# A change to a kernel

A Trainium2 kernel in raw Bass for eight cores. Each change is traced through the code before it is run; then its result is given, and at the end why.

## The inputs

From the reference program:

~~~python
D_MODEL = 1024
BATCH = 8
SEQ = 2048
DEPTH = 2
N_MIXERS = 4
GROUP_WIDTH = D_MODEL // N_MIXERS
D_MIX = N_MIXERS * GROUP_WIDTH
CONV_WIDTH = 31
POOL_WINDOWS = (2, 4, 8, 16)
POOL_GROUP = GROUP_WIDTH // len(POOL_WINDOWS)
SGU_HEADS = 4
SGU_HEAD_DIM = GROUP_WIDTH // SGU_HEADS
SGU_CHUNK = 128
ATT_HEADS = 4
HEAD_DIM = GROUP_WIDTH // ATT_HEADS
KV_DIM = HEAD_DIM
ROPE_DIM = HEAD_DIM // 4
ROPE_THETA = 500000.0
CMP_BLOCK = 32
CMP_STRIDE = 16
SLC_BLOCK = 64
N_SELECT = 8
N_LOCAL = 2
WINDOW = 512
Q_BLOCK = 128
N_BRANCH = 3
D_FF = 4 * D_MODEL
NORM_EPS = 1e-6
NEG_INF = -1e30
FORCE_SCORE = 1e9
IN_WIDTHS = (GROUP_WIDTH, GROUP_WIDTH, GROUP_WIDTH, GROUP_WIDTH, GROUP_WIDTH, ATT_HEADS * HEAD_DIM, KV_DIM, KV_DIM, KV_DIM, KV_DIM, KV_DIM, KV_DIM, ATT_HEADS * N_BRANCH)
D_IN = 5 * GROUP_WIDTH + ATT_HEADS * HEAD_DIM + 6 * KV_DIM + ATT_HEADS * N_BRANCH
def setup_inputs(seed: int = 0) -> dict:
    key = jax.random.key(seed)
    keys = iter(jax.random.split(key, 32))
    f32 = jnp.float32
    L = DEPTH
    def nrm(shape, scale):
        return jax.random.normal(next(keys), shape, f32) * scale
    def gain(shape):
        return 1.0 + nrm(shape, 0.05)
    x = jax.random.normal(next(keys), (BATCH, SEQ, D_MODEL), f32)
    positions = jnp.arange(SEQ, dtype=jnp.int32)[None, :] + jax.random.randint(next(keys), (BATCH, 1), 0, 4096, dtype=jnp.int32)
    return {
        'x': x,
        'positions': positions,
        'pre_mix_norm': gain((L, D_MODEL)),
        'post_mix_norm': gain((L, D_MODEL)),
        'pre_ffn_norm': gain((L, D_MODEL)),
        'post_ffn_norm': gain((L, D_MODEL)),
        'w_in': nrm((L, D_MODEL, D_IN), D_MODEL ** -0.5),
        'conv_w': nrm((L, CONV_WIDTH, GROUP_WIDTH), CONV_WIDTH ** -0.5),
        'conv_b': nrm((L, GROUP_WIDTH), 0.02),
        'conv_ln_g': gain((L, GROUP_WIDTH)),
        'conv_ln_b': nrm((L, GROUP_WIDTH), 0.02),
        'pool_w': nrm((L, len(POOL_WINDOWS), POOL_GROUP, POOL_GROUP), POOL_GROUP ** -0.5),
        'pool_scale': 1.0 + nrm((L, GROUP_WIDTH), 0.1),
        'sgu_ln_g': gain((L, GROUP_WIDTH)),
        'sgu_ln_b': nrm((L, GROUP_WIDTH), 0.02),
        'sgu_w': nrm((L, SGU_HEADS, SGU_CHUNK, SGU_CHUNK), SGU_CHUNK ** -0.5),
        'sgu_b': 1.0 + nrm((L, SGU_HEADS, SGU_CHUNK), 0.05),
        'cmp_k_pe': nrm((L, CMP_BLOCK, KV_DIM), 0.1),
        'cmp_k_w1': nrm((L, CMP_BLOCK * KV_DIM, KV_DIM), (CMP_BLOCK * KV_DIM) ** -0.5),
        'cmp_k_w2': nrm((L, KV_DIM, KV_DIM), KV_DIM ** -0.5),
        'cmp_v_pe': nrm((L, CMP_BLOCK, KV_DIM), 0.1),
        'cmp_v_w1': nrm((L, CMP_BLOCK * KV_DIM, KV_DIM), (CMP_BLOCK * KV_DIM) ** -0.5),
        'cmp_v_w2': nrm((L, KV_DIM, KV_DIM), KV_DIM ** -0.5),
        'w_out': nrm((L, D_MIX, D_MODEL), D_MIX ** -0.5),
        'ffn_w1': nrm((L, D_MODEL, D_FF), D_MODEL ** -0.5),
        'ffn_w2': nrm((L, D_FF, D_MODEL), D_FF ** -0.5),
    }
~~~

## The kernel

This version passes the check below. Parts that the changes do not touch are left out, as marked.

~~~python
import math
import numpy as np
from contextlib import ExitStack
import concourse.bass as bass
import concourse.mybir as mybir
from concourse.bass_utils import run_bass_kernel_spmd
F32 = mybir.dt.float32
BF16 = mybir.dt.bfloat16
I32 = mybir.dt.int32
AF = mybir.ActivationFunctionType
ALU = mybir.AluOpType
AX = mybir.AxisListType
S = 2048
D = 1024
NG = 4
DIN = 1932
DFF = 4096
L = 2
NU = L * NG
# ... lines 20 to 24 left out
class Signal:
# ... lines 26 to 30 left out
    def inc(self, *event):
        self.count += self.by
        self.values[event] = self.count
        return self.sem, self.by
    def at(self, *event):
        return self.sem, self.values.get(event, self.by)
    def last(self):
        return self.sem, self.count
# ... lines 39 to 42 left out
    def wait_ge(self, sem, value):
        if self.seen.get(id(sem), 0) < value:
            self.seen[id(sem)] = value
            self.engine.wait_ge(sem, value)
def merged(*threads):
    heads = [[next(t), t] for t in threads]
    while heads:
        head = min(heads, key=lambda h: h[0])
        try:
            head[0] = next(head[1])
        except StopIteration:
            heads.remove(head)
# ... lines 55 to 83 left out
PARAM_SHAPES = {
    "p_cols": [128, L * 18], "post": [L, 2, D], "chan": [L, 1280],
    "w_a": [L, 2, 128, 4 * 384], "w_b": [L, 2, 128, 4 * 396], "w_feat": [L, 5, 128, 2048],
    "conv_pk": [L, 128, 4096], "pool_wd": [L, 128, 256], "sgu_wT": [L, 128, 512], "sgu_b": [L, 512],
    "cmp_pe": [128, L, 32], "cmp_w1": [L, 128, 2048], "cmp_w2": [128, L, 64],
    "w_out": [L, 4, 128, 2048], "ffn_w1": [L, 16, 128, 2048], "ffn_w2": [L, 16, 128, 2048],
# ... lines 90 to 97 left out
NWS = 7
# ... lines 99 to 114 left out
FIRST = [sum(len(STEPS[v % NG]) for v in range(u)) for u in range(NU + 1)]
# ... lines 116 to 140 left out
def mixer_plan(u):
# ... lines 142 to 150 left out
    for n in range(ns + LAG):
# ... lines 152 to 156 left out
        if 0 < u < NU - 1 and n - 1 in N1_SQ or u and n == CONV_AT[2]:
# ... lines 158 to 173 left out
MIX = [mixer_plan(u) for u in range(NU)]
FFN = Plan([(None, 4.0)] + [(("w1", n), 1.73) for n in range(32)] + [(("w2", n), 0.865) for n in range(64)])
# ... lines 176 to 181 left out
            return t0 + (t1 - t0) * (p - p0) / (p1 - p0)
def mt(u, name, k, after=0):
    p = MIX[u].end[name, k] if after else MIX[u].begin[name, k]
    return (joined(p) if u == 1 else u - 0.12 + p) + 1e-4 * after
def nt(u, k, after=0):
    return mt(u - 1, "s", k, after)
def ft(v, name, k, after=0):
    b, e = (v + 1 if v else 0.88), v + 2
    return b + (e - b) * FFN.end[name, k] + 1e-4 * after if after else b + (e - b) * FFN.begin[name, k]
def xt(v, k):
    return v + 2.055 + 0.02 * k if v < NU - 1 else ft(v, "w2", 60 + k, 3)
def fp(v, name, k, share):
    return ft(v, name, k) + share * (ft(v, name, k, 1) - ft(v, name, k))
def build_program(tables):
    nc = bass.Bass("TRN2", target_bir_lowering=False, dynamic_dma_scratch_size=4096)
    def din(name, shape, dt=F32):
        return nc.dram_tensor(name, list(shape), dt, kind="ExternalInput").ap()
    x_d = din("x", [S, D])
    pos_d = din("positions", [128, 17], I32)
    P = {n: din(n, s) for n, s in PARAM_SHAPES.items()}
    C = {n: din(n, s) for n, s in CONST_SHAPES.items()}
# ... lines 203 to 208 stand in the diff
        def signal(name, by=1):
            return Signal(st.enter_context(nc.semaphore(name)), tables.setdefault(name, {}), by)
        def dma_signal(name):
            return signal(name, 16)
        ps = st.enter_context(nc.psum_tensor("ps", [128, 8, 512], F32))
        psb = ps[:].rearrange("p b n -> p (b n)").bitcast(BF16).rearrange("p (b n) -> p b n", b=8)
        xm = sb("xm", [128, 4, D])
        xf = sb("xf", [128, 4, D])
        hT = sb("hT", [128, 8, 512], BF16)
        hT2 = sb("hT2", [128, 8, 512], BF16)
        hn = sb("hn", [128, 4, D], BF16)
        fT = sb("fT", [128, 32, 512], BF16)
        ws = sb("ws", [128, NWS, 2048], BF16)
        wm = sb("wm", [128, NWM, 2048], BF16)
        yb = sb("yb", [128, 4, 512])
        wpk = sb("wpk", [128, 8, 8, 64], BF16)
        RG = sb("RG", [128, 8 * 270], BF16)
        gT = sb("gT", [128, 2, 544], BF16)
        kslc = sb("kslc", [128, S], BF16)
        kwin = sb("kwin", [128, S], BF16)
        vaug = sb("vaug", [128, 16, 2, 65], BF16)
# ... lines 230 to 247 left out
        peT = sb("peT", [128, L, 32], BF16)
        w2kv = sb("w2kv", [128, L, 64], BF16)
        cols = sb("cols", [128, L, 18])
# ... lines 251 to 294 left out
            return tmpA[:, k // 2, 256 * (k % 2):256 * (k % 2) + 256]
        def ffn_in(u):
            return (hT[:].rearrange("p c t -> p (c t)") if u else fTflat[:, 24 * 512:32 * 512]).rearrange("p (i d) -> p i d", i=4)
        def head_bank(u):
            return 4 if u == 1 else 0
        def conv_bank(u):
            return 0 if u else 4
        otmp = RG[:, 1024:2048].bitcast(F32).rearrange("p (h t d) -> p h t d", h=2, t=4)
        y2 = fT[:, 20:28, :].rearrange("p n t -> p (n t)").bitcast(F32).rearrange("p (i c) -> p i c", i=4)
        r2 = fT[:, 28:32, :].rearrange("p n t -> p (n t)").bitcast(F32).rearrange("p (i c) -> p i c", i=2)
        cosT, sinT, nsinT = trig[:, 0], trig[:, 1], trig[:, 2]
        invwin, invcnt = invp[:, 0:2], invp[:, 2:34].rearrange("p (c t) -> p c t", c=2)
        sgub = kwin[96:97, 0:512]
        sgub4 = sgub.rearrange("p (h t) -> p h t", h=4)
        const_in = dma_signal("const_in")
        pos_in = dma_signal("pos_in")
        ident_in = dma_signal("ident_in")
        mask_in = dma_signal("mask_in")
        param_in = dma_signal("param_in")
        wpk_in = dma_signal("wpk_in")
        bc_in = dma_signal("bc_in")
        post_in = [dma_signal(f"post_in{n}") for n in range(2)]
# ... lines 317 to 322 stand in the diff
        x2_out = [dma_signal(f"x2_out{n}") for n in range(4)]
        gcopy = [dma_signal(f"gcopy{ch}") for ch in range(2)]
        gcopy_p = [dma_signal(f"gcopy_p{ch}") for ch in range(2)]
        gcopy_a = [dma_signal(f"gcopy_a{ch}") for ch in range(2)]
        pe_hn = signal("pe_hn")
        pe_tok = signal("pe_tok")
        pe_feat = signal("pe_feat")
        pe_qk = signal("pe_qk")
        pe_cmp = signal("pe_cmp")
        pe_cq = signal("pe_cq")
        pe_cp = signal("pe_cp")
        pe_conv = signal("pe_conv")
        pe_ct = signal("pe_ct")
        pe_pool = signal("pe_pool")
        pe_sgu = signal("pe_sgu")
        pe_sel = signal("pe_sel")
        pe_s = signal("pe_s")
        pe_pv = signal("pe_pv")
        pe_ot = signal("pe_ot")
        pe_out = signal("pe_out")
        pe_w1 = signal("pe_w1")
        pe_w2 = signal("pe_w2")
# ... lines 345 to 391 left out
        def second(v):
            if v < NU - 1:
                return [divmod(n, 4) for n in range(64)]
            return [divmod(n, 4) for n in range(36)] + [(j, ti) for ti in range(4) for j in range(9, 16)]
        T, A, V, G_ = nc.tensor, nc.scalar, nc.vector, nc.gpsimd
        def rows(u, i):
            t0 = (4 * (u % NG) + i) * 128
            return slice(t0, t0 + 128)
        def early(u, k):
            return u == 0 and k >= 4
        def turn(u, k):
            return NPIECE * u + k - (10 if u else 0)
        def piece(u, k):
            if early(u, k):
                return fTflat[:, 2048 * ((k - 4) % 6):2048 * ((k - 4) % 6 + 1)]
            return wm[:, turn(u, k) % NWM, :]
        def piece_in(u, k):
            return fm_in[(k - 4) % 6] if early(u, k) else wm_in[turn(u, k) % NWM]
        def user(u, k):
            if early(u, k):
                return (0, k - 6) if k >= 10 else None
            n = turn(u, k) - NWM
# ... lines 414 to 419 stand in the diff
        def wait_copy(q, u, ch):
            q.wait_ge(*dve_feat.at(u, 2 * ch + 1))
            if u:
                q.wait_ge(*pe_conv.at(u - 1, 1))
                q.wait_ge(*pe_ot.at(u - 1))
        def sync_program():
            q = Queue(nc.sync)
            dma = nc.sync.dma_start
            def load_x(u, i, what):
                if what == "n1":
                    if u == 1:
                        q.wait_ge(*dve_hn.at(0, "mix", i))
                    elif u:
                        q.wait_ge(*x1_out[i].at(u - 2))
                        q.wait_ge(*dve_hn.at(u - 2, "ffn", i))
                elif u < NU - 1:
                    q.wait_ge(*dve_hn.at(u + 1, "mix", i))
                else:
                    q.wait_ge(*x1_out[i].at(u - 1))
                if u >= NG:
                    q.wait_ge(*x2_out[i].at(u - NG))
                src = x_d if u < NG else x2_d
                dma(out=xm[:, i, :], in_=src[rows(u, i), :]).then_inc(*xm_in[i].inc(what, u))
            def mixer():
                yield -1.0
                dma(out=posi[:], in_=pos_d).then_inc(*pos_in.inc())
# ... lines 446 to 450 left out
                for u in range(NU):
                    g = u % NG
                    for ch in range(2):
                        yield mt(u, "feat", 2 * ch + 1, 3)
                        wait_copy(q, u, ch)
                        for s in range(4):
                            for b in range(2):
                                dma(out=G[32 * s:32 * s + 32, 4 * ch + b, :], in_=gP[32 * b:32 * b + 32, ch, s % 2, s // 2:s // 2 + 270]).then_inc(*gcopy[ch].inc(u))
                    if u == 0:
                        dma(out=bc[:].rearrange("p a c -> p (a c)"), in_=P["chan"][0].partition_broadcast(128)).then_inc(*bc_in.inc(0))
                    if 0 < u < NU - 1:
# ... lines 462 to 464 left out
                    if u == 0:
                        yield mt(u, "s", 0)
                        for w in range(2):
                            dma(out=gpost[:, w, :], in_=P["post"][0, w].partition_broadcast(128)).then_inc(*post_in[w].inc(0))
                    if u == NG - 1:
# ... lines 470 to 472 left out
                        dma(out=bc[:].rearrange("p a c -> p (a c)"), in_=P["chan"][1].partition_broadcast(128)).then_inc(*bc_in.inc(1))
# ... lines 474 to 476 left out
                    if u:
                        yield from tail(u)
                    if u == NG - 1:
                        dma(out=gpost[:, 0, :], in_=P["post"][1, 0].partition_broadcast(128)).then_inc(*post_in[0].inc(1))
            def tail(u):
                for i in range(4):
                    yield mt(u, "out", 2 * i + 1, 6)
                    q.wait_ge(*dve_x.at(u, i))
                    dma(out=x1_d[u // NG, rows(u, i), :], in_=xm[:, i, :]).then_inc(*x1_out[i].inc(u))
            def feed():
                for v in range(NU):
                    for i in range(4):
                        yield ft(v, "w2", 8 + 4 * i)
                        if v:
                            q.wait_ge(*x2_out[i].at(v - 1))
                        q.wait_ge(*x1_out[i].at(v))
                        dma(out=xf[:, i, :], in_=x1_d[v // NG, rows(v, i), :]).then_inc(*xf_in[i].inc(v))
            def finish():
                for v in range(NU):
                    for i in range(4):
                        yield xt(v, i) + 1e-3
                        q.wait_ge(*dve_x2.at(v, i))
                        dst = x2_d if v < NG else out_d
# ... lines 500 to 506 stand in the diff
        def pool_program():
            q = Queue(nc.gpsimd)
            dma = nc.gpsimd.dma_start
            def load_wm(u, k):
                l = u // NG
                if user(u, k) is not None:
                    uu, kk = user(u, k)
                    name, j = PIECES[kk]
                    if name in ("A1", "A", "B1", "B"):
                        q.wait_ge(*pe_tok.at(uu, name, j))
                    elif name == "feat":
                        q.wait_ge(*pe_feat.at(uu, j))
                    elif name == "hid":
                        q.wait_ge(*pe_cmp.at(uu, "hid"))
                    else:
                        q.wait_ge(*pe_out.at(uu, j))
                slot = piece(u, k)
                if k < 2:
                    t = dma(out=slot[:, 0:1536], in_=P["w_a"][l, k])
                elif k < 4:
                    t = dma(out=slot[:, 0:1584], in_=P["w_b"][l, k - 2])
                elif k < 8:
                    t = dma(out=slot, in_=P["w_feat"][l, k - 4])
                elif k < 9:
                    t = dma(out=slot[:, 0:1024], in_=P["w_feat"][l, 4, :, 0:1024])
                elif k < 10:
                    t = dma(out=slot, in_=P["cmp_w1"][l])
                else:
                    t = dma(out=slot, in_=P["w_out"][l, k - 10])
                t.then_inc(*piece_in(u, k).inc(u, k))
            def wm_time(u, k):
# ... lines 538 to 543 left out
                uu, kk = user(u, k)
                return mt(uu, *PIECES[kk], 1)
            def layer(l):
                dma(out=wpk[:].rearrange("p g a m -> p (g a m)"), in_=P["conv_pk"][l]).then_inc(*wpk_in.inc())
                dma(out=poolw[:].rearrange("p c m -> p (c m)"), in_=P["pool_wd"][l]).then_inc(*wpk_in.inc())
                dma(out=sguwT[:].rearrange("p h t -> p (h t)"), in_=P["sgu_wT"][l]).then_inc(*wpk_in.inc())
                dma(out=sgub, in_=P["sgu_b"][l:l + 1]).then_inc(*wpk_in.inc(l))
# ... lines 551 to 554 left out
            def newton(x, y, t, name, steps=(0, 1, 2)):
                for k in steps:
                    if k:
                        q.wait_ge(*pool_step.last())
                    G_.tensor_tensor(t, y, y, op=ALU.mult).then_inc(*pool_step.inc())
                    q.wait_ge(*pool_step.last())
                    G_.tensor_tensor(t, t, x, op=ALU.mult).then_inc(*pool_step.inc())
                    q.wait_ge(*pool_step.last())
                    G_.tensor_scalar(t, t, -0.5, 1.5, op0=ALU.mult, op1=ALU.add).then_inc(*pool_step.inc())
                    q.wait_ge(*pool_step.last())
                    G_.tensor_tensor(y, y, t, op=ALU.mult).then_inc(*(pool_step.inc() if k < 2 else pool_ln.inc(*name)))
            def mixer():
                yield -1.0
                dma(out=identb[:], in_=C["c_ident"]).then_inc(*ident_in.inc())
                q.wait_ge(*xm_in[0].at("n1", 0))
                for k in range(NWM):
                    load_wm(0, k)
                for k in range(4, 10):
                    load_wm(0, k)
                q.wait_ge(*dve_const.at("zeros"))
                dma(out=kslc[64:96, :], in_=C["c_ebig"]).then_inc(*mask_in.inc())
                dma(out=vcmp[:, 64:97], in_=C["c_overlap"]).then_inc(*mask_in.inc())
                dma(out=tri[:].rearrange("p a t -> p (a t)"), in_=C["c_tri"]).then_inc(*mask_in.inc())
                dma(out=selB[:].rearrange("p i j -> p (i j)"), in_=C["c_sel"]).then_inc(*mask_in.inc("all"))
                dma(out=peT[:].rearrange("p l k -> p (l k)"), in_=P["cmp_pe"].rearrange("p l k -> p (l k)")).then_inc(*param_in.inc())
                dma(out=w2kv[:], in_=P["cmp_w2"]).then_inc(*param_in.inc("all"))
                layer(0)
                yield from together(*[work(u) for u in range(NU)])
            def work(u):
# ... lines 584 to 589 left out
                if u < NU - 1:
# ... lines 591 to 595 left out
                for what, k, t in sorted(todo, key=lambda e: e[2]):
# ... lines 597 to 599 left out
                    elif what == "copy":
                        wait_copy(q, u, k)
                        for s in range(4):
                            for b in range(2, 4):
                                dma(out=G[32 * s:32 * s + 32, 4 * k + b, :], in_=gP[32 * b:32 * b + 32, k, s % 2, s // 2:s // 2 + 270]).then_inc(*gcopy_p[k].inc(u))
                    elif what == "wpk":
                        q.wait_ge(*pe_conv.at(u - 1, 1))
                        q.wait_ge(*pe_sgu.at(u - 1, 1))
                        layer(1)
                    elif what == "sguw":
                        mask_gating(k)
                    elif what == "v":
                        q.wait_ge(*dve_bn.at(u, "v"))
                        newton(bns[:, :, 7], nv[:, 0], nv[:, 1], (u, "v"))
                    elif what == "conv":
                        q.wait_ge(*dve_conv.at(u, "seed"))
                        newton(bnc[:, :, 7], nc_[:, 0], nc_[:, 1], (u, "conv"))
                    elif what == "n1":
                        q.wait_ge(*dve_bn.at(u + 1, "n1"))
                        newton(ssm[:, 0, :], nx[:, 0], nx[:, 1], (u + 1, "n1"))
                    else:
                        pt = PT[0:32 * g + 32, k, :]
                        q.wait_ge(*act_pc.at(u, k))
# ... lines 623 to 641 stand in the diff
                for v in range(NU - 1):
                    yield ft(v, "w2", 63, 6)
                    q.wait_ge(*dve_bn.at(v, "f"))
                    newton(nf[:, 2], nf[:, 0], nf[:, 1], (v, "f"))
            merged(mixer(), feed(), finish())
        def pe_program():
            q = Queue(nc.tensor)
            def wait_wm(u, k):
                q.wait_ge(*piece_in(u, k).at(u, k))
            def head(u):
                l, g = divmod(u, NG)
                b0 = head_bank(u)
                qr = rotated(u)[1]
                for i in range(4):
                    yield mt(u, "hT", i)
                    if u == 0:
                        q.wait_ge(*ident_in.at())
                    elif u == 1:
                        q.wait_ge(*act_pool.at(0, 1))
                        q.wait_ge(*dve_sgu.at(0, 1))
                    else:
                        q.wait_ge(*dve_hT.at(u - 1, "ffn"))
# ... lines 664 to 718 left out
            def compress(u):
                l, g = divmod(u, NG)
# ... lines 721 to 750 left out
                t.then_inc(*pe_cmp.inc(u, "w2"))
# ... lines 752 to 770 left out
            def convolve(u):
                l, g = divmod(u, NG)
# ... lines 773 to 815 left out
            def attend(u):
                l, g = divmod(u, NG)
# ... lines 818 to 837 left out
                def values(n):
# ... lines 839 to 847 left out
                    last = n + 2 >= len(steps) or steps[n + 2][0:2] != (br, hp)
                    for qt in range(qlo, qhi + 1):
                        c0 = (qt - 4 * g) * 65
                        t = T.matmul(ps[:, 2 + h % 2, c0:c0 + 65], lhsT=PT[:, N % NPT, (qt - qlo) * 128:(qt - qlo + 1) * 128],
                                     rhs=vaug[:, kt, br, :], start=(first and qt == qlo), stop=(last and qt == qhi))
# ... lines 853 to 861 left out
            def tail(u):
                l, g = divmod(u, NG)
# ... lines 864 to 878 left out
                for n in range(8):
                    yield mt(u, "out", n)
                    i, dh = divmod(n, 2)
# ... lines 882 to 900 left out
                    t.then_inc(*pe_hn.inc(u, "ffn", i))
            def mixer():
                for u in range(NU):
                    if u != 1:
                        yield from head(u)
                    if u:
                        yield from compress(u)
                        yield from convolve(u)
                        yield from attend(u)
                        yield from tail(u)
                    else:
                        yield from together(compress(u), convolve(u), attend(u))
            def feed():
                for v in range(NU):
                    for n in range(32):
                        yield ft(v, "w1", n)
                        q.wait_ge(*dve_hT.at(v, "ffn"))
                        q.wait_ge(*act_hT.at(v, "ffn"))
                        if n >= 4:
                            q.wait_ge(*act_relu.at(v, n - 4))
                        elif v:
                            q.wait_ge(*act_y.at(v - 1, 1, n))
# ... lines 923 to 929 stand in the diff
                            w = ws[:, slot, c * 256 + (n % 2) * 128:c * 256 + (n % 2 + 1) * 128]
                            t = T.matmul(ps[:, 4 + n % 4, :], lhsT=w, rhs=hT2[:, c, :], start=(c == 0), stop=(c == 7))
                        t.then_inc(*pe_w1.inc(v, n))
                    for place, (j, ti) in enumerate(second(v)):
                        yield ft(v, "w2", place)
# ... lines 935 to 941 stand in the diff
                                q.wait_ge(*act_y.at(v, 0, ti))
                            else:
                                q.wait_ge(*act_relu.at(v, 28 + ti))
                        for c in range(4):
                            if c == 2:
                                yield fp(v, "w2", place, 0.5)
                            t = T.matmul(ps[:, 4 + ti, :], lhsT=fT[:, s8 * 4 + c, ti * 128:(ti + 1) * 128], rhs=ws[:, slot, c * 512:(c + 1) * 512],
                                         start=(s8 == 0 and c == 0), stop=(s8 == 7 and c == 3))
                        t.then_inc(*pe_w2.inc(v, n))
            merged(mixer(), tail(0), head(1), feed())
        def act_program():
            q = Queue(nc.scalar)
            def std(u, which, i):
                w = ("mix", "y", "ffn").index(which)
                q.wait_ge(*act_ss.at(u, which, i))
                A.activation(out=stm[:, w, i:i + 1], in_=ssm[:, w, i:i + 1], func=AF.Sqrt, bias=epsb[:, 0:1]).then_inc(*act_std.inc(u, which, i))
            def squares(u, i):
                if u > 1:
                    q.wait_ge(*pe_hn.at(u - 1, "mix", i))
                    q.wait_ge(*dve_vtok.at(u - 1, 3))
                    q.wait_ge(*pool_ln.at(u - 1, "n1"))
                elif u:
# ... lines 964 to 969 left out
            def head(u):
                l, g = divmod(u, NG)
# ... lines 972 to 1034 left out
            def compress(u):
                l, g = divmod(u, NG)
# ... lines 1037 to 1063 left out
            def convolve(u):
                l, g = divmod(u, NG)
# ... lines 1066 to 1070 left out
            def attend(u):
                l, g = divmod(u, NG)
                for n, (br, hp, h, kt, qlo, qhi) in enumerate(STEPS[g]):
                    N = FIRST[u] + n
                    ncol = (qhi - qlo + 1) * 128
                    if 0 < u < NU - 1 and n in N1_SQ:
# ... lines 1077 to 1089 left out
            def tail(u):
                l, g = divmod(u, NG)
# ... lines 1092 to 1118 left out
                if u:
                    q.wait_ge(*pe_w1.at(u - 1, 31))
# ... lines 1121 to 1123 left out
            def mixer():
                yield -0.9
                A.dma_start(out=cols[:].rearrange("p l c -> p (l c)"), in_=P["p_cols"]).then_inc(*const_in.inc())
                A.dma_start(out=invp[:], in_=C["c_invpool"]).then_inc(*const_in.inc("all"))
                q.wait_ge(*dve_const.at("zeros"))
                A.activation(out=stf[:, 0:1], in_=epsb[:, 0:1], func=AF.Sqrt)
                for i in range(4):
                    squares(0, i)
                    std(0, "mix", i)
                q.wait_ge(*dve_ang.at("ang"))
                A.activation(out=trig[:, 0:2].rearrange("p a i j -> p (a i j)"), in_=tmpA[:, 0, 0:272], func=AF.Sin).then_inc(*act_sin.inc())
                for u in range(NU):
                    if u != 1:
                        yield from head(u)
                    if u:
                        yield from compress(u)
                        yield from convolve(u)
                        yield from attend(u)
                        yield from tail(u)
                    else:
                        yield from together(compress(u), convolve(u), attend(u))
# ... lines 1145 to 1149 left out
            def feed():
                for v in range(NU):
                    for n in range(32):
                        yield ft(v, "w1", n, 1)
                        q.wait_ge(*pe_w1.at(v, n))
                        if v and n < 8:
                            q.wait_ge(*(dve_f.at(v, n - 2) if n > 1 else pe_w2.at(v - 1, 63)))
                        elif n >= 4:
                            q.wait_ge(*dve_f.at(v, n - 4))
                            if v and n < 12:
                                q.wait_ge(*dve_x2.at(v - 1, n - 8))
                        A.activation(out=relu_out(v, n), in_=ps[:, 4 + n % 4, :], func=AF.Relu).then_inc(*act_relu.inc(v, n))
                    for dh in range(2):
                        for ti in range(4):
                            n = 32 * dh + 28 + ti
                            yield ft(v, "w2", n, 1)
                            q.wait_ge(*pe_w2.at(v, n))
                            if dh == 0:
                                q.wait_ge(*dve_f.at(v, 28 + ti))
                                A.copy(yb[:, ti, :], ps[:, 4 + ti, :])
                            elif v < NU - 1:
                                A.copy(y2[:, ti, :], ps[:, 4 + ti, :])
                            q.wait_ge(*act_y.last())
                            if dh == 0 and v:
                                q.wait_ge(*dve_bn.at(v - 1, "f"))
                            A.activation(out=ps[:, 4 + ti, :] if dh == 0 or v < NU - 1 else hT[:, ti, :], in_=ps[:, 4 + ti, :], func=AF.Square, scale=1.0 / 32, accum_out=ssf[:, ti, dh:dh + 1]).then_inc(*act_y.inc(v, dh, ti))
                            if dh and v == NU - 1:
                                q.wait_ge(*act_y.at(v, 1, ti))
                                A.activation(out=stf[:, ti:ti + 1], in_=ssf[:, ti, 0:1], func=AF.Identity, bias=ssf[:, ti, 1:2]).then_inc(*act_sy.inc(v, ti, 0))
                                q.wait_ge(*act_sy.at(v, ti, 0))
                                A.activation(out=stf[:, ti:ti + 1], in_=stf[:, ti:ti + 1], func=AF.Sqrt, bias=epsb[:, 0:1]).then_inc(*act_sy.inc(v, ti, 1))
            merged(mixer(), tail(0), head(1), feed())
        def dve_program():
# ... lines 1183 to 1185 left out
            def after():
                q.wait_ge(*dve_step.last())
# ... lines 1188 to 1255 left out
            def norm_ahead(u, n):
                scale = N1_SCALE if u else (3, 4, 5, 6)
                if u < NU - 1:
# ... lines 1259 to 1264 left out
            def values_norm(u):
                l, g = divmod(u, NG)
# ... lines 1267 to 1278 left out
            def pooling(u, ch):
                l, g = divmod(u, NG)
# ... lines 1281 to 1315 left out
            def head(u):
                l, g = divmod(u, NG)
# ... lines 1318 to 1408 left out
            def compress(u):
                l, g = divmod(u, NG)
                r0 = 32 * g
                yield mt(u, "cw2", 0, 1)
                q.wait_ge(*pe_cmp.at(u, "w2"))
# ... lines 1414 to 1471 left out
            def convolve(u):
                l, g = divmod(u, NG)
# ... lines 1474 to 1511 left out
            def attend(u):
                l, g = divmod(u, NG)
# ... lines 1514 to 1532 left out
                def head_out(br, hp):
# ... lines 1534 to 1540 left out
                    if (br, hp) != (1, 0):
                        q.wait_ge(*dve_oacc.last())
# ... lines 1543 to 1558 left out
            def tail(u):
                l, g = divmod(u, NG)
                yield mt(u, "ot", 0, 1)
                q.wait_ge(*pe_ot.at(u))
                V.tensor_copy(nsaT[:], psb[:, 0, :].rearrange("p (c t) -> p c t", c=2)).then_inc(*dve_nT.inc(u))
                def residual(i):
                    norm(u, "y", i)
                    q.wait_ge(*post_in[0].at(l))
                    q.wait_ge(*xm_in[i].at("res", u))
                    y = ps[:, 2 * (i % 2):2 * (i % 2) + 2, :]
                    step(V.scalar_tensor_tensor(y, y, rsm[:, 1, i:i + 1], gpost[:, 0, :].rearrange("p (a d) -> p a d", a=2), op0=ALU.mult, op1=ALU.mult))
                    after()
                    x = xm[:, i, :].rearrange("p (a d) -> p a d", a=2)
                    V.tensor_tensor(x, y, x, op=ALU.add).then_inc(*dve_x.inc(u, i))
                def ffn_norm(i):
                    norm(u, "ffn", i)
                    V.tensor_scalar(ffn_in(u)[:, i, :], xm[:, i, :], rsm[:, 2, i:i + 1], None, op0=ALU.mult).then_inc(*dve_hn.inc(u, "ffn", i))
                for i in range(4):
                    yield mt(u, "out", 2 * i + 1, 3)
                    residual(i)
                    if i:
                        yield mt(u, "out", 2 * i + 1, 4)
                        ffn_norm(i - 1)
                yield mt(u, "out", 7, 7)
                ffn_norm(3)
                yield mt(u, "hT2", 3, 1)
                q.wait_ge(*pe_hn.at(u, "ffn", 3))
                if u:
                    q.wait_ge(*pe_w1.at(u - 1, 31))
                for c in (0, 1, 4, 5):
                    t = V.tensor_scalar(hT2[:, c, :], psb[:, c // 2, (c % 2) * 512:(c % 2 + 1) * 512], cols[:, l, 8 + c:9 + c], None, op0=ALU.mult)
                t.then_inc(*dve_hT.inc(u, "ffn"))
            def mixer():
                yield -1.0
                start()
                for i in range(4):
                    norm(0, "mix", i)
                    V.tensor_scalar(hn[:, i, :], xm[:, i, :], rsm[:, 0, i:i + 1], None, op0=ALU.mult).then_inc(*dve_hn.inc(0, "mix", i))
                q.wait_ge(*const_in.at("all"))
                for u in range(NU):
                    if u != 1:
                        yield from head(u)
                    if u:
                        yield from compress(u)
                        yield from convolve(u)
                        yield from attend(u)
                        yield from tail(u)
                    else:
                        yield from together(compress(u), convolve(u), attend(u))
            def feed():
                for v in range(NU):
                    for n in range(32):
                        yield ft(v, "w1", n, 2)
                        q.wait_ge(*act_relu.at(v, n))
                        if v:
                            q.wait_ge(*pe_w2.at(v - 1, 63))
                        else:
                            q.wait_ge(*pe_hn.at(0, "ffn", 3))
                            q.wait_ge(*pe_qk.at(1, 2))
                        if v and n == 20:
                            q.wait_ge(*dve_x2.at(v - 1, 3))
                        r = relu_out(v, n)
                        V.tensor_tensor(fT[:, n, :], r, r, op=ALU.mult).then_inc(*dve_f.inc(v, n))
            def finish():
                def fstep(t):
                    return t.then_inc(*dve_fstep.inc())
                def fafter():
                    q.wait_ge(*dve_fstep.last())
                for v in range(NU):
                    last = v == NU - 1
                    if not last:
                        yield ft(v, "w2", 63, 5)
                        q.wait_ge(*act_y.at(v, 1, 3))
                        if v:
                            q.wait_ge(*dve_x2.at(v - 1, 3))
                        step(V.scalar_tensor_tensor(nf[:, 2], ssf[:, :, 0], EPS, ssf[:, :, 1], op0=ALU.add, op1=ALU.add))
                        after()
                        guess(nf[:, 2], nf[:, 0]).then_inc(*dve_bn.inc(v, "f"))
                    for ti in range(4):
                        yield xt(v, ti)
                        if last:
                            q.wait_ge(*act_sy.at(v, ti, 1))
                            fstep(V.reciprocal(rsf[:, ti:ti + 1], stf[:, ti:ti + 1]))
                            fafter()
                            rs, hi = rsf[:, ti:ti + 1], ps[:, 4 + ti, :]
                        else:
                            q.wait_ge(*pool_ln.at(v, "f"))
                            rs, hi = nf[:, 0, ti:ti + 1], y2[:, ti, :]
                        q.wait_ge(*post_in[1].at(v // NG))
                        q.wait_ge(*xf_in[ti].at(v))
                        V.scalar_tensor_tensor(hi, hi, rs, gpost[:, 1, 512:1024], op0=ALU.mult, op1=ALU.mult)
                        fstep(V.scalar_tensor_tensor(yb[:, ti, :], yb[:, ti, :], rs, gpost[:, 1, 0:512], op0=ALU.mult, op1=ALU.mult))
                        fafter()
                        V.tensor_tensor(xf[:, ti, 512:1024], hi, xf[:, ti, 512:1024], op=ALU.add)
                        V.tensor_tensor(xf[:, ti, 0:512], yb[:, ti, :], xf[:, ti, 0:512], op=ALU.add).then_inc(*dve_x2.inc(v, ti))
            merged(mixer(), tail(0), head(1), feed(), finish())
# ... lines 1655 to 1660 left out
def laid_out(inputs):
    w = {n: np.asarray(v, dtype=np.float32) for n, v in inputs.items()}
    o = {}
    def by_partition(v, n):
        return v.reshape(L, n, 128).transpose(0, 2, 1)
    o["p_cols"] = np.concatenate([by_partition(w["pre_mix_norm"], 8), by_partition(w["pre_ffn_norm"], 8), by_partition(w["pool_scale"], 2)],
                                 axis=2).transpose(1, 0, 2).reshape(128, L * 18)
    o["post"] = np.stack([w["post_mix_norm"], w["post_ffn_norm"]], axis=1)
    o["chan"] = np.concatenate([w[n] for n in ("sgu_ln_g", "sgu_ln_b", "conv_b", "conv_ln_g", "conv_ln_b")], axis=1)
    w_in = w["w_in"].reshape(L, 2, 4, 128, DIN).transpose(0, 1, 3, 2, 4)
    o["w_a"] = np.concatenate([w_in[..., 1280:1536], w_in[..., 1664:1728], w_in[..., 1792:1856]], axis=-1).reshape(L, 2, 128, 4 * 384)
    o["w_b"] = np.concatenate([w_in[..., 1024:1280], w_in[..., 1728:1792], w_in[..., 1856:1920], w_in[..., 1920:1932]], axis=-1).reshape(L, 2, 128, 4 * 396)
    f = w["w_in"].reshape(L, 8, 128, DIN).transpose(0, 2, 1, 3)
    feat = np.zeros((L, 10, 128, 1024), np.float32)
    for n, c in enumerate(FEAT_COLS):
        feat[:, n] = f[..., c:c + 128].reshape(L, 128, 1024)
    o["w_feat"] = feat.reshape(L, 5, 2, 128, 1024).transpose(0, 1, 3, 2, 4).reshape(L, 5, 128, 2048)
    pk = np.zeros((L, 4, 32, 8, 8, 2, 32), np.float32)
    for m in range(32):
        for late in range(2):
            taps = np.zeros((L, 32, 8), np.float32)
            taps[:, late:late + 31] = w["conv_w"].reshape(L, 31, 8, 32)[..., m]
            pk[:, :, m, :, :, late, m] = taps.reshape(L, 8, 4, 8).transpose(0, 2, 3, 1)
    o["conv_pk"] = pk.reshape(L, 128, 4096)
    pw = np.zeros((2, 64, L, 2, 2, 64), np.float32)
    for gi in range(4):
        pw[gi % 2, :, :, gi // 2, gi % 2, :] = w["pool_w"][:, gi].transpose(1, 0, 2)
    o["pool_wd"] = pw.reshape(128, L, 256).transpose(1, 0, 2)
    o["sgu_wT"] = w["sgu_w"].transpose(0, 3, 1, 2)
    o["sgu_b"] = w["sgu_b"].reshape(L, 512)
    o["cmp_pe"] = np.concatenate([w[n].transpose(2, 0, 1) for n in ("cmp_k_pe", "cmp_v_pe")], axis=0)
    o["cmp_w1"] = np.concatenate([w[n].reshape(L, 32, 64, 64).transpose(0, 2, 1, 3) for n in ("cmp_k_w1", "cmp_v_w1")], axis=1).reshape(L, 128, 2048)
    o["cmp_w2"] = np.concatenate([w["cmp_k_w2"], w["cmp_v_w2"]], axis=1).transpose(1, 0, 2)
    o["w_out"] = w["w_out"].reshape(L, 2, 4, 128, 2, 512).transpose(0, 4, 1, 3, 2, 5).reshape(L, 4, 128, 2048)
    o["ffn_w1"] = w["ffn_w1"].reshape(L, 8, 128, 16, 256).transpose(0, 3, 2, 1, 4).reshape(L, 16, 128, 2048)
    o["ffn_w2"] = w["ffn_w2"].reshape(L, 8, 4, 128, 2, 512).transpose(0, 4, 1, 3, 2, 5).reshape(L, 16, 128, 2048)
# ... lines 1697 to 1719 left out
~~~

## The check

Each version is built for the chip and then run in the instruction-level simulator with its race detector on. The run must end, and the outputs must be finite and agree with the reference within bounds. A version can fail by a data race, a semaphore race, a deadlock, NaN or inf, wrong values, a read of memory that it has not written, or a refusal by the build. The simulator fills memory that was never written with NaN and refuses most reads of bytes that still belong to an earlier tile.

## Change 1, to the kernel above

~~~diff
--- before.py
+++ after.py
@@ -203,6 +203,7 @@
     out_d = nc.dram_tensor("out", [S, D], F32, kind="ExternalOutput").ap()
     x1_d = nc.dram_tensor("x1_d", [L, S, D], F32, kind="Internal").ap()
     x2_d = nc.dram_tensor("x2_d", [S, D], F32, kind="Internal").ap()
+    wb_d = nc.dram_tensor("wb_d", [L, 32, 128, 2048], BF16, kind="Internal").ap()
     with ExitStack() as st:
         def sb(name, shape, dt=F32):
             return st.enter_context(nc.sbuf_tensor(name, list(shape), dt))
@@ -317,6 +318,8 @@
         wm_in = [dma_signal(f"wm_in{n}") for n in range(NWM)]
         fm_in = [dma_signal(f"fm_in{n}") for n in range(6)]
         ws_in = [dma_signal(f"ws_in{n}") for n in range(NWS)]
+        wb_in = [dma_signal(f"wb_in{n}") for n in range(NWS)]
+        wb_out = [dma_signal(f"wb_out{n}") for n in range(NWS)]
         xm_in = [dma_signal(f"xm_in{n}") for n in range(4)]
         xf_in = [dma_signal(f"xf_in{n}") for n in range(4)]
         x1_out = [dma_signal(f"x1_out{n}") for n in range(4)]
@@ -414,6 +417,19 @@
             if n < 0:
                 return None
             return (0, n) if n < NWM else divmod(n + 10, NPIECE)
+        def landed(v, k):
+            return (wb_in if v % NG else ws_in)[(32 * v + k) % NWS].at(v, k)
+        def free_time(v, k):
+            vv, kk = divmod(32 * v + k - NWS, 32)
+            return ft(vv, "w1", 2 * kk + 1, 1) if kk < 16 else ft(vv, "w2", 4 * (kk - 16) + 3, 1)
+        def wait_free(q, v, k):
+            vv, kk = divmod(32 * v + k - NWS, 32)
+            if kk < 16:
+                q.wait_ge(*pe_w1.at(vv, 2 * kk + 1))
+            else:
+                q.wait_ge(*pe_w2.at(vv, 4 * (kk - 16) + 3))
+            if vv % NG == 0:
+                q.wait_ge(*wb_out[(32 * vv + kk) % NWS].at(vv, kk))
         def wait_shifted(q, u, ch):
             q.wait_ge(*gcopy[ch].at(u))
             q.wait_ge(*(gcopy_p if u else gcopy_a)[ch].at(u))
@@ -500,7 +516,22 @@
                         dma(out=dst[rows(v, i), :], in_=xf[:, i, :]).then_inc(*x2_out[i].inc(v))
                     if v == NG - 1:
                         dma(out=gpost[:, 1, :], in_=P["post"][1, 1].partition_broadcast(128)).then_inc(*post_in[1].inc(1))
-            merged(mixer(), tail(0), feed(), finish())
+            def weights():
+                for v in range(NU):
+                    for k in range(32):
+                        slot = (32 * v + k) % NWS
+                        if v % NG:
+                            yield free_time(v, k)
+                            wait_free(q, v, k)
+                            q.wait_ge(*wb_out[(32 * (v - v % NG) + k) % NWS].at(v - v % NG, k))
+                            dma(out=ws[:, slot, :], in_=wb_d[v // NG, k]).then_inc(*wb_in[slot].inc(v, k))
+                        else:
+                            yield ft(v, "w1", 2 * k, 1) if k < 16 else ft(v, "w2", 4 * (k - 16), 1)
+                            q.wait_ge(*landed(v, k))
+                            dma(out=wb_d[v // NG, k], in_=ws[:, slot, :]).then_inc(*wb_out[slot].inc(v, k))
+            merged(mixer(), tail(0), feed(), finish(), weights())
+            for n in range(NWS):
+                q.wait_ge(*wb_out[n].last())
             for n in range(4):
                 q.wait_ge(*x2_out[n].last())
                 q.wait_ge(*x1_out[n].last())
@@ -623,19 +654,14 @@
                         G_.affine_select(out=pt, in_=pt, pattern=[[1, 512]], compare_op=ALU.is_ge, fill=0.0,
                                          base=g * 512 - 15, channel_multiplier=-16).then_inc(*pool_pc.inc(u, k))
             def feed():
-                for v in range(NU):
+                for v in (0, NG):
                     for k in range(32):
                         n = 32 * v + k
                         if n < NWS:
                             yield 0.45 if n < 3 else mt(1, "B", 3, 5)
                         else:
-                            vv, kk = divmod(n - NWS, 32)
-                            if kk < 16:
-                                yield ft(vv, "w1", 2 * kk + 1, 1)
-                                q.wait_ge(*pe_w1.at(vv, 2 * kk + 1))
-                            else:
-                                yield ft(vv, "w2", 4 * (kk - 16) + 3, 1)
-                                q.wait_ge(*pe_w2.at(vv, 4 * (kk - 16) + 3))
+                            yield free_time(v, k)
+                            wait_free(q, v, k)
                         src = P["ffn_w1"][v // NG, k] if k < 16 else P["ffn_w2"][v // NG, k - 16]
                         dma(out=ws[:, n % NWS, :], in_=src).then_inc(*ws_in[n % NWS].inc(v, k))
             def finish():
@@ -923,7 +949,7 @@
                         else:
                             q.wait_ge(*act_feat.at(1, 4 + n if n else 8))
                         slot = (32 * v + n // 2) % NWS
-                        q.wait_ge(*ws_in[slot].at(v, n // 2))
+                        q.wait_ge(*landed(v, n // 2))
                         for c in range(8):
                             if c in (2, 4, 6):
                                 yield fp(v, "w1", n, c / 8)
@@ -935,7 +961,7 @@
                         n = 4 * j + ti
                         dh, s8 = divmod(j, 8)
                         slot = (32 * v + 16 + j) % NWS
-                        q.wait_ge(*ws_in[slot].at(v, 16 + j))
+                        q.wait_ge(*landed(v, 16 + j))
                         q.wait_ge(*dve_f.at(v, 4 * s8 + 3))
                         if s8 == 0:
                             if dh:
~~~

### Trace

1. The hunks, in order.
 - `wb_d`: new Internal DRAM tensor [2, 32, 128, 2048] in BF16.
 - `wb_in`, `wb_out`: 7 + 7 new DMA semaphores, one pair for each `ws` slot.
 - Helpers `landed`, `free_time`, `wait_free`, over `ws_in`, `wb_in`, `wb_out`, `pe_w1`, `pe_w2`.
 - Sync: thread `weights()` stores `ws` slots to `wb_d` at v = 0, 4 and loads them back at the other v. Final waits on `wb_out` are added.
 - Pool `feed`: v only in (0, 4), with the helpers for time and waits.
 - PE `feed`: two `ws_in` waits become `landed` waits.

2. Operands and names. `dma(out=wb_d[v // NG, k], in_=ws[:, slot, :])` has 128 x 2048 BF16 on both sides, as does the load back. The Trainium skill (DMA: Bandwidth & Descriptors) ties a casting DMA to GpSimd. The F32 to BF16 cast stays on `nc.gpsimd`, and the sync copies cast nothing. Each row is contiguous, so descriptors are few. `wb_d`'s indices reach L-1 = 1 and 31, within bounds. SBUF does not grow. The helpers are defined before the engine programs and use signals made above them. The skill gives 256 semaphores per core. The printed signals are several dozen, but the act and dve lists are left out, so the total cannot be formed. Fourteen more is a small growth.

3. Who owns each slot, with n = 32v + k and slot n % 7?
 - v=0, k=0..6: Pool loads without a wait, as before.
 - v=0, k=7: slot 0, `divmod(0, 32)` = (0, 0). Pool waits `pe_w1.at(0, 1)` and, since 0 % 4 == 0, `wb_out[0].at(0, 0)`. Both readers of (0,0), the PE and the store, are finished.
 - v=0, k=31: slot 3, n-7 = 24, so `pe_w2.at(0, 35)` and `wb_out[3].at(0, 24)`.
 - v=1, k=0: n = 32, slot 4, previous user (0,25). Sync waits `pe_w2.at(0, 39)` and `wb_out[4].at(0, 25)`.
 - v=1, k=7: n = 39, slot 4, previous user (1,0). It waits `pe_w1.at(1, 1)`. Nothing stored that slot, so no `wb_out` wait is due.
 - v=4, k=0: n = 128, slot 2, previous user (3,25), n = 121, slot 2. Pool waits `pe_w2.at(3, 39)`. PE passed `landed(3, 25)` = `wb_in[2]` before that matmul, so the sync load has landed before Pool overwrites it.
 - v=5, k=6: n = 166, slot 5, previous user (4,31). It waits `pe_w2.at(4, 63)` and `wb_out`.
 - v=7, k=31: n = 255, slot 3, previous user (7,24), `pe_w2.at(7, 35)`. `second(7)` still runs places 0..35 in plain order, and afterwards j = 9..15 occupy exactly the seven slots.
 Every overwrite follows its readers.

4. Is `wb_d` written before it is read? The load (1, k) waits `wb_out[(32 * (v - v % NG) + k) % NWS].at(v - v % NG, k)`. For v=1, k=0 that is `wb_out[0].at(0, 0)` = 16. For v=6, k=10 it is index (128+10) % 7 = 5, event (4, 10). The store of (4,10) uses slot 138 % 7 = 5 and records the same event. The skill says that two DMAs on one queue are not ordered and that only the full completion count is; this wait supplies it. Each DRAM block is written once per layer, so no write-after-read arises.

5. Does the store read a filled slot? `q.wait_ge(*landed(v, k))` with v % 4 == 0 gives `ws_in[slot].at(v, k)`, the semaphore that Pool's load increments. PE takes the same semaphore for v = 0, 4 and `wb_in` otherwise. The events are (v, k) on both sides; w2 uses (v, 16 + j), matching k = 16..31.

6. Can two in-flight DMAs share a semaphore ambiguously, as the skill warns?
 - `wb_out[0]` at v=0: stores k = 0, 7, 14, 21, 28, values 16 to 80. The store (0,7) needs `ws_in` of (0,7), whose load was issued only after Pool saw `wb_out[0]` >= 16. One store is in flight per semaphore at most, and the same chain holds further on.
 - The sync wait for 16 before load (1,0) may come while store (0,28) is in flight, but the count was already at 64 before that store was issued. It cannot be met by partial increments of a later store.
 - Across layers, `wb_out[0]`'s next store in v=4 comes on the same queue after sync has waited on (0,28), for the load (1,28).
 - `wb_in[4]`: (1,0) then (1,7). The second load follows `pe_w1.at(1, 1)`, which follows PE's wait for the first.
 - `ws_in`: the v=4 loads follow `pe_w2` of v=3, long after the v=0 loads were consumed.

7. Do in-order queues form a cycle at v=0? Store (0,k) stands at `ft(0, "w1", 2k, 1)`, and Pool's wait for it at `ft(0, "w1", 2k+1, 1)`, which is later. For w2 the places are 4(k-16) and 4(k-16)+3, again later. Store (0,k) itself waits for Pool's load, placed at the freeing of (0,k-7), which is earlier. For n = 3..6 Pool stands at `mt(1, "B", 3, 5)`. PE's first w1 waits `act_feat.at(1, 8)`, and PE needs these same loads at a place before sync's. The ordering is consistent.

8. The thread is not monotone: `free_time(1, 0)` = `ft(0, "w2", 39, 1)`, but all 32 stores of v=0 come first. Does the late position block PE? `merged` puts load (1,0) right after store (0,31), at `ft(0, "w2", 60, 1)`. FFN length is 4 + 32·1.73 + 64·0.865 = 114.7 if the units simply add up, so place 60 ends near 0.977 and the time is about 1.975. PE needs (1,0) at `ft(1, "w1", 0)` >= 2.0. Store (0,31) needs Pool's load, which needs `pe_w2.at(0, 35)`. None needs a v=1 weight. For v=4 the same figures are about 5.98 against 6.0. This costs prefetch time, not correctness.

9. Can another sync wait stand in front of a weight load that its own event needs? `tail` waits `dve_x.at(u, i)` at offset 6, and DVE stands at offset 3. `finish` waits `dve_x2` at `xt + 1e-3`, DVE at `xt`. `feed` waits `x2_out.at(v - 1)` at `ft(v, "w2", 8 + 4i)`, after `xt(v-1)` = v + 1.055 and on, and `x1_out.at(v)`, whose store stands before `ft(v)`. `wait_copy` waits mixer events of earlier times. All go from earlier to later. The places of the `load_x` calls are in lines left out, so those remain unchecked.

10. Waits removed from Pool: the `pe_w1`/`pe_w2` waits of v = 1..3, 5..7. Does a neighbour rely on them? `load_wm` waits `pe_tok`, `pe_feat`, `pe_cmp` or `pe_out`. `layer(1)` waits `pe_conv` and `pe_sgu`. The copies use `wait_copy`, and the newtons wait `dve_bn` or `dve_conv`. `finish` writes `nf[:, 0]` after `dve_bn.at(v, "f")`, which follows DVE's wait for `dve_x2.at(v - 1, 3)`. None reads or writes `ws`. The printed users carry their own waits.

11. End of run: `wb_out[n].last()` is taken after `merged` has traced every store, so it is the true final count. The last `wb_in` loads are awaited by PE, whose results feed `x2_out`. No DMA is left unwaited.

12. Values: the stored bytes are the BF16 slot contents, so v=1..3 see the same weights as a fresh cast from the same layer `v // NG`.

13. Weighing. No fault was found. The riskiest access is the reuse of a `ws` slot while its store to `wb_d` may still read it, closed by `if vv % NG == 0: q.wait_ge(*wb_out[...].at(vv, kk))`. The next is deadlock on the busier sync queue, whose printed waits all point backward in time, with the hidden `load_x` places as the remaining doubt. The forecast is a pass.

Verdict before the run: it passes the check (chance of passing: 86 in 100).

### Result

The version passed the check. It also gave the right result on a Trainium2 chip.

## Why change 1 passed

A near version deadlocked:

~~~text
DeadlockException: Deadlock detected!
simulate(): machine quiescent with 5 timeline(s) still parked — deadlock:
  Core 0: PL waits for PE, PE waits for PL.
  Core 0: PL is stuck at I-1280 (EventSemaphore, just before kernel.py:663): pe_w1 (Sem171) is 0 and must be >= 2. PE I-3574 (Matmult, kernel.py:954) would add 1, but comes 11 instructions after I-3563, where PE is stuck; 255 more instructions would add to it.
  Core 0: PE is stuck at I-3563 (EventSemaphore, just before kernel.py:954): ws_in0 (Sem119) is 16 and must be >= 464. PL I-1282 (DMACopy, kernel.py:663) would add 16, but comes 2 instructions after I-1280, where PL is stuck; 35 more instructions would add to it.
[cut]
~~~

From that version to this one:

~~~diff
--- before.py
+++ after.py
@@ -319,4 +319,5 @@
         fm_in = [dma_signal(f"fm_in{n}") for n in range(6)]
         ws_in = [dma_signal(f"ws_in{n}") for n in range(NWS)]
+        wb_in = [dma_signal(f"wb_in{n}") for n in range(NWS)]
         wb_out = [dma_signal(f"wb_out{n}") for n in range(NWS)]
         xm_in = [dma_signal(f"xm_in{n}") for n in range(4)]
@@ -417,4 +418,6 @@
                 return None
             return (0, n) if n < NWM else divmod(n + 10, NPIECE)
+        def landed(v, k):
+            return (wb_in if v % NG else ws_in)[(32 * v + k) % NWS].at(v, k)
         def free_time(v, k):
             vv, kk = divmod(32 * v + k - NWS, 32)
@@ -522,8 +525,8 @@
                             wait_free(q, v, k)
                             q.wait_ge(*wb_out[(32 * (v - v % NG) + k) % NWS].at(v - v % NG, k))
-                            dma(out=ws[:, slot, :], in_=wb_d[v // NG, k]).then_inc(*ws_in[slot].inc(v, k))
+                            dma(out=ws[:, slot, :], in_=wb_d[v // NG, k]).then_inc(*wb_in[slot].inc(v, k))
                         else:
                             yield ft(v, "w1", 2 * k, 1) if k < 16 else ft(v, "w2", 4 * (k - 16), 1)
-                            q.wait_ge(*ws_in[slot].at(v, k))
+                            q.wait_ge(*landed(v, k))
                             dma(out=wb_d[v // NG, k], in_=ws[:, slot, :]).then_inc(*wb_out[slot].inc(v, k))
             merged(mixer(), tail(0), feed(), finish(), weights())
@@ -947,5 +950,5 @@
                             q.wait_ge(*act_feat.at(1, 4 + n if n else 8))
                         slot = (32 * v + n // 2) % NWS
-                        q.wait_ge(*ws_in[slot].at(v, n // 2))
+                        q.wait_ge(*landed(v, n // 2))
                         for c in range(8):
                             if c in (2, 4, 6):
@@ -959,5 +962,5 @@
                         dh, s8 = divmod(j, 8)
                         slot = (32 * v + 16 + j) % NWS
-                        q.wait_ge(*ws_in[slot].at(v, 16 + j))
+                        q.wait_ge(*landed(v, 16 + j))
                         q.wait_ge(*dve_f.at(v, 4 * s8 + 3))
                         if s8 == 0:
~~~

The weak point is that two engines load `ws`: Pool at v = 0 and 4, Sync at the others. `Signal.inc` does `self.count += self.by` and stores the value under the event as the program is written, not as it runs. The numbers are reachable in order only if one queue issues all of a signal's increments, or the writing order is the running order. `wb_in`, chosen by `landed`, gives Sync's loads their own count.

In the near version both queues incremented `ws_in[slot]`. Slot 0 has 14 Sync loads in v = 1..3 and 14 in v = 5..7, so 28 in all. If Sync's were numbered first, event (0, 0) gets 28 * 16 + 16 = 464, exactly the value PE waits for while `ws_in0` is 16. The order of the program calls is not printed, but the number fits it. PE therefore never starts the first FFN matmul, and Pool waits for `pe_w1` to reach 2 before reusing slot 0.

With the split, (0, 0) on `ws_in[0]` is 16. This rule comes from the code; the message confirms it. A store still reading a reused slot is excluded separately by the `wb_out` wait in `wait_free`.

The trace in hindsight. The forecast was right. Steps 3, 4 and 6 decided it: slot reuse, the DRAM write before its read, and single DMAs in flight per semaphore all hold on recount. 

The gap is in steps 5 and 6. They match events and in-flight transfers, but do not ask how `Signal.inc` numbers an event when two engine programs issue increments. That is the reason for `wb_in`, and the near version broke there.

Step 2 left the semaphore total open and step 9 the hidden `load_x` places. The pass settles both: the build accepted the total, and no deadlock followed. Step 8's length of 114.72 assumed that units add up, but its conclusion needs only the order.

To carry over. When DMA loads of one buffer are split between two engine queues and wait values are numbered as the programs are written, check that each semaphore's numbering matches the run order, for example by giving each queue its own semaphore. Recompute the first consumer's wait value by hand.
